# A change to a kernel

A Trainium2 kernel in raw Bass. Each change is traced through the code before it is run; then its result is given, and at the end why.

## The inputs

From the reference program:

~~~python
D_MODEL = 1024
BATCH = 1
SEQ = 512
DEPTH = 2
CHUNK = 64
MIX_WIDTH = D_MODEL
ATT_HEADS = 8
ATT_HEAD_DIM = 64
ATT_WIDTH = ATT_HEADS * ATT_HEAD_DIM
LEFT_CHUNKS = 8
BAND = (LEFT_CHUNKS + 1) * CHUNK
REL_CLIP = 256
RET_HEADS = 4
RET_HEAD_DIM = 128
RET_WIDTH = RET_HEADS * RET_HEAD_DIM
SPLIT_WIDTHS = (ATT_WIDTH, ATT_WIDTH, ATT_WIDTH, ATT_WIDTH,
                RET_WIDTH, RET_WIDTH, RET_WIDTH, RET_WIDTH)
IN_WIDTH = sum(SPLIT_WIDTHS)
EPS = 1e-6
ROPE_BASE = 10000.0
NEG_INF = -1e30
DEPTH_2 = 1
D_MIX = D_MODEL
N_MIXERS = 4
GROUP_W = D_MIX // N_MIXERS
HEAD_DIM = 64
N_HEADS_GROUP = GROUP_W // HEAD_DIM
QK_SCALE = HEAD_DIM ** -0.5
POOL_WINDOWS = (2, 4, 8, 16)
POOL_CH = GROUP_W // len(POOL_WINDOWS)
MAX_WINDOW = 16
RWKV_DECAY_LORA = 64
RWKV_A_LORA = 64
RWKV_GATE_LORA = 128
RWKV_COLS = 3 * GROUP_W + RWKV_DECAY_LORA + RWKV_A_LORA + RWKV_GATE_LORA
RWKV_GN_EPS = 64e-5
GLA_GATE_LORA = 16
GLA_GATE_TAU = 16.0
GLA_COLS = 4 * GROUP_W + GLA_GATE_LORA
def setup_inputs(seed=0):
    out = dict(first_inputs(seed))
    for name, value in second_inputs(seed + 1).items():
        if name != "x":
            out[name + "_2"] = value
    return out
def setup_inputs(seed=0):
    import zlib
    import numpy as np
    out = dict(_drawn_inputs(seed))
    spreads = {}
    factors = {'rel_bias': 6.771,
     'pool_b_2': 8.0,
     'rwkv_w2_2': 2.879,
     'rwkv_k_k_2': 15.825,
     'rwkv_ln_w_2': 2.683,
     'rwkv_ln_b_2': 29.314}
    for name, (base, spread) in spreads.items():
        noise = np.random.default_rng([zlib.crc32(name.encode()), seed]).standard_normal(out[name].shape)
        drawn = base * np.exp(spread * noise) if base else spread * noise
        out[name] = __import__('jax').numpy.asarray(drawn.astype(out[name].dtype))
    for name, factor in factors.items():
        out[name] = (out[name] * factor).astype(out[name].dtype)
    return out
~~~

## The kernel

This version passes the check below. Parts that the changes do not touch are left out, as marked.

~~~python
import itertools
import math
from contextlib import ExitStack
import concourse.bass as bass
import numpy as np
from concourse import mybir
F32 = mybir.dt.float32
F32R = mybir.dt.float32r
I32 = mybir.dt.int32
ALU = mybir.AluOpType
ACT = mybir.ActivationFunctionType
AX_X = mybir.AxisListType.X
# ... lines 13 to 26 left out
G = 256
# ... lines 28 to 38 left out
FFN_NORM, MIX_NORM, LAST_NORM = (2, 4), 3, 6
MID_NORM = FFN_NORM[0]
GAINS = ("gain0", "gain1", "final norm_ffn1", "norm_mix", "norm_ffn2", "final_gain", "norm_final")
NEXT_NORM = {0: 1, 1: MID_NORM, 2: MIX_NORM, 3: 4, 4: LAST_NORM}
BEFORE_NORM = {b: a for a, b in NEXT_NORM.items()}
TIME_BEFORE = {1: 0, 2: 1, MIX_NORM: 2, 4: MIX_NORM, LAST_NORM: 4}
ATT_STEPS = [(j, q) for j in range(ATT_HEADS // 2) for q in range(TT)]
OUT_PIECES = ((0, 2), (2, 4), (4, 6), (6, 7), (7, 8))
# ... lines 47 to 63 left out
for _sem, _names in (
        ("rwkv operands by T", "sigma in,a gate in,gate out,key norm,key turned,bonus in,tokA turned,tokB turned"),
        ("rwkv operands by S", "rwkv tanh,rwkv sigmoid,sigma,a gate,g tok,key squares,key spread,rwkv exps,rwkv fades,bonus,tokA,tokB,"
                               "rwkv own,X preset,XT preset"),
        ("rwkv operands by V", "key floored,key scaled,sigma summed,sigma before,rE,rwkv landed,rwkv mixed"),
        ("inverse by T", "AT product,X product,A_ak product,Gv product,M_rk product,M_rb product,W1 product,"
                         "W2T product,X step,XT step,Pm product"),
        ("inverse by V", "X made,AT,X,XT made,A_ak,M_rk,M_rb,W2T"),
        ("inverse by S", "Pm,Gv,W1")):
    SHARED_BY.update((_name, _sem) for _name in _names.split(","))
class Signals:
    def __init__(self, nc, ctx, known):
        self.nc, self.ctx, self.known = nc, ctx, known
        self.sems, self.count, self.at, self.bank = {}, {}, {}, {}
    def sem(self, name):
        if self.known is None:
            name = "counting"
        if name not in self.sems:
            self.sems[name] = self.ctx.enter_context(self.nc.semaphore(name.replace(" ", "_")))
        return self.sems[name]
    def loads(self, name):
        self.count.setdefault(name, 0)
        return self.sem(name)
    def of(self, name, *key):
        if self.known is None:
            return self.sem(name), 1
        name, value = self.known[(name, *key)]
        return self.sem(name), value
class Engine:
    def __init__(self, e, signals):
        self.e, self.signals, self.last, self.seen = e, signals, None, {}
    def up(self, name, *key, by=1):
        s, sem = self.signals, SHARED_BY.get(name, name)
        s.count[sem] = s.count.get(sem, 0) + by
        s.at[(name, *key)] = self.last = (sem, s.count[sem])
        return s.sem(sem), by
    def mark(self, name, *key):
        if self.last:
            self.signals.at[(name, *key)] = self.last
    def before(self):
        return self.signals.sem(self.last[0]), self.last[1]
    def wait_ge(self, sem, value):
# ... lines 106 to 111 stand in the diff
        product = lambda g: [t["w_tok"][n, g, u] for u in range(4)]
        order += [t["w_rot"][n, f] for f in range(8)] + product(0) + product(1) + product(2)
        order += [t["w_qk"][n, f] for f in QK_ORDER] + [t["w_ag"][n, f] for f in range(4)]
        order += [t["w_out"][n, g, half, pair] for g, half, pair in OUT_STEPS]
    def feed_forward(which):
        units = [t["w_ffn_in"][which, f] for f in range(2 * FT)]
        return units + [t["w_ffn_out"][which, f][:, a:min(a + UNIT, D_FF)]
                        for f in range(KT) for a in range(0, D_FF, UNIT)]
    def mixer_tiles(*tiles):
        return [t["w_mix_f"][f] for f in tiles]
    def mixer_group(g):
        return [t["w_mix_tok"][g, u] for u in range(4)]
    order += feed_forward(0)
    order += mixer_tiles(0, 1)
    order += mixer_tiles(10, 12, 11, 13) + mixer_group(0)
    order += [t["w_mix_ga"]] + mixer_tiles(14, 16, 15, 17)
    values, projections = mixer_group(1), mixer_tiles(*range(2, 10))
    order += values[0:3] + [projections[0], values[3]] + projections[1:]
    order += [t["w_mix_out"][f] for f in range(KT)] + [t["w_mix_out_rwkv"][u] for u in range(2)]
    return order + feed_forward(1)
class Region:
    def __init__(self, nc, names, at, end):
        self.nc, self.names, self.at, self.end = nc, names, -(-at // 32) * 32, end
    def room(self, name, *shape, dt=F32):
        self.names[name] = self.names.get(name, 0) + 1
        size = -(-int(np.prod(shape)) * 4 // 32) * 32
        assert self.at + size <= self.end, (name, self.at + size, self.end)
        h = self.nc.alloc_sbuf_tensor_at(f"sb_{name}_{self.names[name]}", [P, *shape], dt, offset=self.at)
        self.at += size
        return h[(slice(None),) * (1 + len(shape))]
class Memory:
    def __init__(self, nc, ctx):
        names = {}
        region = lambda at, end: Region(nc, names, at, end)
        stay = region(nc.sbuf_base, nc.sbuf_usable_end // 32 * 32)
        end = stay.end
        self.x = stay.room("x", KT, SEQ)
        self.raw = stay.room("raw", RAW, UNIT)
# ... lines 150 to 157 left out
        self.inv_rms = stay.room("inv_rms", SEQ)
        self.inv_rms_t = stay.room("inv_rms_t", TT)
# ... lines 160 to 163 left out
        self.cos, self.sin = stay.room("cos", SEQ), stay.room("sin", SEQ)
        self.weighed_sum, self.inv_mid = self.cos, self.sin
# ... lines 166 to 173 left out
    def layer(self, region, phase_at, end, first):
# ... lines 175 to 186 left out
        m.rot = r.room("rot", 4, SEQ)
# ... lines 188 to 207 left out
    def mixers(self, region, rotary_at, xg_at, phase_at, end):
# ... lines 209 to 211 left out
        m.rows = r.room("rows", 2, G)
        m.lora = r.room("lora", 2, G)
        m.gla_w2 = r.room("gla_w2", G)
# ... lines 215 to 217 left out
        m.y_tok = {name: r.room(f"y_{name}", TT, G) for name in ("hgrn", "rwkv", "gla")}
# ... lines 219 to 247 left out
        kept_at = end - 4 * TT * G
        m.g_tok = region(kept_at, end).room("g_tok", TT, G)
# ... lines 250 to 259 left out
        m.W1 = region(at_AT, kept_at).room("W1", TT, G)
        r = region(y_at, kept_at)
        m.y_high = r.room("y_high", KT, SEQ, dt=F32R)
        m.offset = r.room("offset", TT, G)
# ... lines 264 to 266 left out
        m.U = flat(m.kkE).rearrange("p (a b) -> p a b", b=G)
# ... lines 268 to 301 left out
def over_tiles(ap, n=TT):
    return ap.unsqueeze(1).to_broadcast([P, n, ap.shape[-1]])
# ... lines 304 to 309 left out
    both = bass.AP(left.tensor, left.offset, [list(left.ap[0]), [2 * size, n], [right.offset + size - left.offset, 2],
                                              [1, size]])
# ... lines 312 to 320 left out
def landed(name, t):
    by_vector = name not in ("rg", "v") and (name != "av" or t % 2)
    return name + (" landed by V" if by_vector else " landed by S")
def squares_by(norm):
    return "squares added" if norm == 0 else "squares pooled"
def tensor_engine(e, s, mem, units):
    p, of, bank = Engine(e, s), s.of, s.bank
    banks, x = mem.banks, mem.x
    emptied, held, turn, used = [None] * BANKS, set(), [0], [0]
    def take(key, freed_by):
        i = turn[0] % BANKS
        while i in held:
            turn[0] += 1
            i = turn[0] % BANKS
        turn[0] += 1
        if emptied[i]:
            p.wait_ge(*of(*emptied[i]))
        bank[key], emptied[i] = i, freed_by
        return i
# ... lines 340 to 396 left out
                    a = (mem.xg_high[:, k, blk(t)], mem.xg_low[:, k, blk(t)])
                    last = three_passes(banks[i][:, :], a, (high[:, c], low[:, c]), k == 0, k == KT - 1)
                    step += 1
                    if step == 8:
                        last.then_inc(*p.up("weights used", n))
                    elif step % (8 // pieces) == 0:
                        yield
            if u < KT // 2 - 1:
                yield
        p.mark(name, key)
        for i in out:
            held.discard(i)
        yield
    def rms_norm(n):
        rms_sums(n)
        rms_spread(n)
    def rms_sums(n):
        p.wait_ge(*of(squares_by(n), n, KT - 1))
        i = take(("rms", n), ("rms root", n))
        for t in range(TT):
            e.matmul(banks[i][:, t:t + 1], mem.square_sum[:, blk(t)], mem.ones[:, 0:1], start=True,
                     stop=True).then_inc(*p.up("rms", n))
    def spread(i, column, *signal):
        for t in range(TT):
            made = e.matmul(banks[i][:, blk(t)], column[:, t:t + 1].to_broadcast([P, P]), mem.ident, start=True, stop=True)
        made.then_inc(*p.up(*signal))
    def rms_spread(n):
        i = take(("rms spread", n), ("rms ready", n))
        p.wait_ge(*of("rms side", n))
        spread(i, mem.inv_rms_t, "rms spread", n)
    def last_norm():
        n = LAST_NORM
        i = take(("rms", n), None)
        sums = ((("squares pooled", n, KT - 2), mem.square_sum), (("square", n, KT - 1), mem.square[:, (KT - 1) % 2, :]))
        for k, (made, squares) in enumerate(sums):
            p.wait_ge(*of(*made))
            for t in range(TT):
# ... lines 434 to 442 stand in the diff
        p.wait_ge(*of("squares weighed", KT - 1))
        i = take(("rms", n), ("mid scaled",))
        for k, sums in enumerate((mem.square_sum, mem.weighed_sum)):
            for t in range(TT):
                at = 4 * k + t
                e.matmul(banks[i][:, at:at + 1], sums[:, blk(t)], mem.ones[:, 0:1], start=True,
                         stop=True).then_inc(*p.up("rms", n))
    def mid_spread():
        i = take(("mid spread",), ("mid ready",))
        p.wait_ge(*of("mid scaled"))
        spread(i, mem.mid_roots[:, 0, :], "mid spread")
        i = take(("rms spread", MID_NORM), ("rms ready", MID_NORM))
        p.wait_ge(*of("rms side", MID_NORM))
        spread(i, mem.inv_rms_t, "rms spread", MID_NORM)
    def output_product(n, n_units, k_tiles, rhs, made):
        for f in range(KT):
            feature_major(("out", n, f), ("out added", n, f), n_units, k_tiles, rhs, made)
    def xg_low(n):
        return lambda k: ("xg low", n, k)
    def layer(n):
        m = mem.layers[n]
        p.mark("TensorE at", "layer", n)
        def projected(name, f, *freed_by):
            feature_major((name, n, f), freed_by, 1, KT, xg, xg_low(n))
        for f in range(8):
            name = "rq" if f < 4 else "rk"
            projected(name, f % 4, "rotated", n, name, f % 4 // 2)
            if f == 2:
                rms_sums(n)
            elif f == 3:
                rms_spread(n)
        for _ in token_major("rv", n, 1, n):
            pass
        def ret_scores(pair, j):
            width = (TT - j) * P
            out = [banks[take(("ret scores", n, 2 * pair + k, j), ("decayed", n, 2 * pair + k, j))][:, 0:width]
                   for k in range(2)]
# ... lines 480 to 488 left out
        def ret_values(h):
            i = take(("ret values", n, h), ("ret normed", n, h))
# ... lines 491 to 542 left out
        def turn_inverses(j):
            i = take(("inverses", n, j), ("inverse rows", n, j))
            p.wait_ge(*of("inverses spread", n, j))
# ... lines 546 to 608 left out
    def keep_busy(n):
        i = take(("unread", turn[0]), None)
        for _ in range(n):
            e.matmul(banks[i][:, :], mem.ones, mem.inv_rms, start=True, stop=True)
    def mixers():
# ... lines 614 to 619 left out
        rms_norm(n)
# ... lines 621 to 626 left out
        def linear_attention(name, fill):
# ... lines 628 to 638 left out
            def scores(n):
                size, x2 = ORDER[n], m.E2[n % 2]
                p.wait_ge(*of("factors", name, n))
                if size <= 64:
                    two = [take(("pairs", name, n, k), ("pairs taken", name, n, k)) for k in range(2)]
                    for g in range(2):
                        for t in range(TT):
                            for k, i in enumerate(two):
                                et, at = x2[64 * k:64 * k + 64, g, blk(t)], g * G + t * 64
# ... lines 648 to 676 left out
            for half in range(2):
# ... lines 678 to 681 left out
                for t in (2 * half, 2 * half + 1):
                    for h in HEADS:
# ... lines 684 to 691 left out
                        at = (t % 2) * G + h * 64
# ... lines 693 to 722 left out
        def operand_steps():
# ... lines 724 to 736 left out
            for half in range(2):
                i = take(("gate out", half), ("g tok", half))
                p.wait_ge(*of("rwkv sigmoid"))
                for j in range(2):
                    group(banks[i][:, j * G:(j + 1) * G], [(m.mixed[:, 7, blk(2 * half + j)], m.lora[:, 1, :])],
                          "gate out", half)
            for f in range(2):
                i = take(("key turned", f), ("key scaled", f))
                p.wait_ge(*of("key spread"))
# ... lines 746 to 769 left out
    def inverse(m):
# ... lines 771 to 815 left out
        def side_products():
            for two in HEAD_PAIRS:
                gram("A_ak", two, m.kI, m.kkE)
                yield
                for h in two:
                    v_cols = slice(G + h * 64, G + (h + 1) * 64)
# ... lines 822 to 874 left out
    def recurrence(m):
# ... lines 876 to 899 left out
        for c in range(n_chunks):
# ... lines 901 to 918 left out
            if c < n_chunks - 1:
                i = take(("S step", c), ("S", c + 1))
                p.wait_ge(*of("U", c))
                for f in range(2):
                    lo, hi = blk(f), slice(G + f * P, G + (f + 1) * P)
                    group(banks[i][:, lo], [(m.tokA[r, t, hi], m.tokB[r, t, hi]),
                                            (m.tokB[r, t, lo], m.U[r, t, lo])], "S step", c)
            if c % 2 == 1:
                p.wait_ge(*of("U", c))
                p.wait_ge(*of("M_rb", 3))
                for h in HEADS:
                    v_cols, o_cols = slice(G + h * 64, G + (h + 1) * 64), slice(h * 64, (h + 1) * 64)
# ... lines 931 to 971 left out
def vector_engine(e, s, mem, units):
    v, of, x = Engine(e, s), s.of, mem.x
    done, used = [0], [0]
    def bank(*key):
        return mem.banks[s.bank[key]]
    def tt(out, a, b, op, *signal):
        v.wait_ge(*v.before())
        e.tensor_tensor(out, a, b, op).then_inc(*v.up(*signal))
# ... lines 980 to 998 left out
    STEP = ("VectorE step",)
    def fence(*key):
        v.mark("VectorE at", *key)
        for name in ("TensorE at", "ScalarE at", "GpSimdE at"):
            if s.known and (name, *key) in s.known:
                v.wait_ge(*of(name, *key))
    def split_through(end):
        while done[0] < min(end, len(units)):
            n = done[0]
            done[0] += 1
            width, slot = units[n].shape[-1], n % SPLIT
            v.wait_ge(*of("weights high", n))
            tt(mem.w_low[:, slot, 0:width], mem.raw[:, n % RAW, 0:width],
               mem.w_high[:, slot, 0:width].bitcast(F32), ALU.subtract, "weights split", n)
    def use(n=1):
        for _ in range(n):
            split_through(used[0] + SPLIT)
            used[0] += 1
    def xg_low(norm, f):
        v.wait_ge(*of("xg high", norm, f))
        stt(mem.xg_low[:, f, :], x[:, f, :], mem.col(GAINS[norm], f), mem.xg_high[:, f, :].bitcast(F32),
            ALU.mult, ALU.subtract, "xg low", norm, f)
    def sum_squares(norm):
        split_through(used[0] + SPLIT)
        for f in range(1, KT):
            v.wait_ge(*of("square", norm, f))
            tt(mem.square_sum, mem.square_sum, mem.square[:, f % 2, :], ALU.add, "squares added", norm, f)
    def rms_norm(n):
        v.mark("VectorE at norm", n)
        v.wait_ge(*of("rms root", n))
        recip(mem.inv_rms_t, mem.inv_rms_t, "rms side", n)
    def weigh(f):
        v.wait_ge(*of("square", LAST_NORM, f))
        ts(x[:, f, :], x[:, f, :], mem.col(GAINS[LAST_NORM], f), None, ALU.mult, ALU.bypass, *STEP)
    def last_norm():
        n = LAST_NORM
        weigh(KT - 1)
        v.wait_ge(*of("rms root", n))
# ... lines 1037 to 1043 stand in the diff
    def weigh_square(f):
        v.wait_ge(*of("square", MID_NORM, f))
        if f:
            stt(mem.weighed_sum, mem.square[:, f % 2, :], mem.mid_weight[:, f:f + 1], mem.weighed_sum, ALU.mult,
                ALU.add, "squares weighed", f)
        else:
            ts(mem.weighed_sum, mem.square_sum, mem.mid_weight[:, 0:1], None, ALU.mult, ALU.bypass,
               "squares weighed", 0)
    def mid_norm():
        n, (inv_mid, squares, inv_ffn) = MID_NORM, (mem.mid_roots[:, k, :] for k in range(3))
        v.mark("VectorE at norm", n)
        v.wait_ge(*of("mid root"))
        recip(inv_mid, inv_mid, *STEP)
        tt(squares, inv_mid, inv_mid, ALU.mult, *STEP)
        tt(squares, bank("rms", n)[:, TT:2 * TT], squares, ALU.mult, "mid scaled")
        v.wait_ge(*of("rms root", n))
        recip(inv_ffn, inv_ffn, *STEP)
        tt(mem.inv_rms_t, inv_mid, inv_ffn, ALU.mult, "rms side", n)
    def layers_normed(f):
        v.wait_ge(*of("mid ready"))
        stt(x[:, f, :], x[:, f, :], mem.col("final_gain", f), mem.inv_mid, ALU.mult, ALU.mult, *STEP)
    def rounded_low(low, value, high, *key):
        v.wait_ge(*of("y high", *key))
        tt(low, value, high.bitcast(F32), ALU.subtract, "y low", *key)
    def added(n, f, factor):
        v.wait_ge(*of("out", n, f))
        stt(x[:, f, :], bank("out", n, f)[:, :], factor, x[:, f, :], ALU.mult, ALU.add, "out added", n, f)
    def output_product(n, n_units, factor):
        for f in range(KT):
            use(n_units)
            added(n, f, factor)
            if NEXT_NORM[n] != LAST_NORM:
                xg_low(NEXT_NORM[n], f)
            elif f:
                weigh(f - 1)
    def rotary_tables():
        m = mem.layers[0]
        TWO_PI = 2 * math.pi
        part1 = 6.28125
        part2 = round((TWO_PI - part1) * 2 ** 21) / 2 ** 21
        part3 = TWO_PI - part1 - part2
        v.wait_ge(*v.before())
        e.tensor_copy(m.pos_f, m.positions).then_inc(*v.up(*STEP))
        ts(m.angle, m.pos_f, mem.col("inv_freq", 0), None, ALU.mult, ALU.bypass, *STEP)
        ts(m.turns, m.angle, 1.0 / TWO_PI, ROUND, ALU.mult, ALU.add, *STEP)
        ts(m.turns, m.turns, ROUND, None, ALU.subtract, ALU.bypass, *STEP)
        for part in (part1, part2, part3):
            stt(m.angle, m.turns, -part, m.angle, ALU.mult, ALU.add, *STEP)
        ts(m.angle, m.angle, math.pi * (1 - 1e-7), -math.pi * (1 - 1e-7), ALU.min, ALU.max, "angle")
# ... lines 1093 to 1103 stand in the diff
            tt(t1, bank(*a)[:, :], cos, ALU.mult, *STEP)
            v.wait_ge(*of(*b))
            tt(t2, bank(*b)[:, :], sin, ALU.mult, *STEP)
            tt(out[:, 2 * pair, :], t1, t2, ALU.subtract, *STEP)
            tt(t1, bank(*b)[:, :], cos, ALU.mult, *STEP)
            tt(t2, bank(*a)[:, :], sin, ALU.mult, *STEP)
            tt(out[:, 2 * pair + 1, :], t1, t2, ALU.add, "rotated", n, name, pair)
        use()
        v.wait_ge(*of("rms ready", n))
        v.wait_ge(*of("rotary"))
        tt(cos, mem.cos, mem.inv_rms, ALU.mult, *STEP)
        tt(sin, mem.sin, mem.inv_rms, ALU.mult, *STEP)
        for name in ("rq", "rk"):
            for pair in range(2):
                rotate(name, pair)
                use()
        def product(name, pieces):
            for u in range(KT // 2):
                use()
                for piece in range(pieces):
                    if u == KT // 2 - 1 and piece == pieces - 1:
                        for t in range(TT):
                            if landed(name, t) == name + " landed by V":
                                v.wait_ge(*of(name, n))
                                ts(m.tok[name][:, t, :], bank(name, n, t)[:, :], mem.inv_rms_t[:, t:t + 1], None,
                                   ALU.mult, ALU.bypass, landed(name, t), n, t)
                    yield
        for _ in product("rv", 1):
            pass
        offs = [0, 512, 896, 1152]
        def ret_scores(pair, j):
            width = (TT - j) * P
            v.wait_ge(s.loads("decays"), 16 * (n + 1))
            for h in (2 * pair, 2 * pair + 1):
                v.wait_ge(*of("ret scores", n, h, j))
                tt(m.att[:, h, offs[j]:offs[j] + width], bank("ret scores", n, h, j)[:, 0:width],
                   m.decays[:, h, 0:width], ALU.mult, "decayed", n, h, j)
        def ret_inverse(h):
# ... lines 1142 to 1150 left out
        def queries(f):
            out = m.qT[:, f, :] if f < 4 else m.kT[:, f - 4, :]
            v.wait_ge(*of("qk", n, f))
            stt(out, bank("qk", n, f)[:, :], -ATT_DIM ** -0.5 if f < 4 else 1.0, mem.inv_rms, ALU.mult, ALU.mult,
# ... lines 1155 to 1163 left out
        def filler():
# ... lines 1165 to 1169 left out
            for f in range(4):
# ... lines 1171 to 1173 left out
                tt(m.feat["ag"][:, f, :], bank("ag", n, f)[:, :], mem.inv_rms, ALU.mult, "ag scaled", n, f)
# ... lines 1175 to 1240 left out
    def feed_forward(w):
# ... lines 1242 to 1244 left out
        (mid_norm() if n == MID_NORM else rms_norm(n))
        for f in range(FT):
# ... lines 1247 to 1251 left out
            v.wait_ge(*of("rms ready", n))
            tt(m.gate[:, b, :], bank("gate", w, f)[:, :], mem.inv_rms, ALU.mult, "gate scaled", w, f)
            v.wait_ge(*of("up", w, f))
            tt(m.up[:, b, :], bank("up", w, f)[:, :], mem.inv_rms, ALU.mult, "up scaled", w, f)
# ... lines 1256 to 1260 left out
    def mixers():
# ... lines 1262 to 1264 left out
        rms_norm(n)
        memset(m.p_in[:, :, 0:m.pad], 0.0, *STEP)
        tt(small[:, 168:170], mem.columns("pool_b"), mem.columns("pool_scale"), ALU.mult, "pool shift")
        v.wait_ge(*of("rms ready", n))
        for f in range(2):
            v.wait_ge(*of("pool in", f))
            tt(m.p_in[:, f, m.pad:], bank("pool in", f)[:, :], mem.inv_rms, ALU.mult, "pool in landed", f)
        def linear_attention(name, fill, mix):
# ... lines 1273 to 1304 left out
            for h in HEADS:
                v.wait_ge(*of("near product", name, h))
                tt(tiles(m.near[:, near_slot(h), :]), tiles(bank("near", name, h)[:, :]), over_tiles(mem.ident), ALU.mult,
# ... lines 1308 to 1331 left out
            def finish():
                squares = groups_of(flat(k2 if name == "hgrn" else mem.square), G)
                v.wait_ge(*of("mixed landed", name, 1))
                tt(squares, y, y, ALU.mult, *STEP)
                width = G if name == "hgrn" else 64
                n_norms = TT * G // width
# ... lines 1338 to 1344 left out
                tt(y, y, v2[:, :, G:], ALU.mult, "y made", name)
# ... lines 1346 to 1360 left out
        for f in range(2):
            use()
            v.wait_ge(*of("hgrn q", f))
            tt(q2[:, f, :], bank("hgrn q", f)[:, :], mem.inv_rms, ALU.mult, "hgrn q landed", f)
            use()
            v.wait_ge(*of("hgrn k", f))
            tt(k2[:, f, :], bank("hgrn k", f)[:, :], mem.inv_rms, ALU.mult, "hgrn k landed", f)
# ... lines 1368 to 1376 left out
        def gla_steps():
# ... lines 1378 to 1380 left out
            tt(m.ga[0:16, :], bank("gla a", 0)[0:16, :], mem.inv_rms[0:16, :], ALU.mult, "gla a landed")
# ... lines 1382 to 1385 left out
            for f in range(2):
                use()
                v.wait_ge(*of("gla q", f))
                stt(q2[:, f, :], bank("gla q", f)[:, :], 0.125, mem.inv_rms, ALU.mult, ALU.mult, "gla q landed", f)
# ... lines 1390 to 1392 left out
                tt(k2[:, f, :], bank("gla k", f)[:, :], mem.inv_rms, ALU.mult, "gla k landed", f)
# ... lines 1394 to 1407 left out
        def rwkv_steps():
            for f in range(8):
# ... lines 1410 to 1414 left out
                tt(shifted, bank("rwkv", f)[:, :], mem.inv_rms, ALU.mult, "rwkv landed", f)
# ... lines 1416 to 1472 left out
    def inverse(m, finish_gla):
        fence("inverse")
        def masked(what, out, h, mask):
            v.wait_ge(*of(what + " product", h))
            tt(chunks(out), chunks(bank(what, h)[:, 0:TT * CHUNK]), over_tiles(mask), ALU.mult, what, h)
        def first_pairs(what, ap, h, mask, *signal):
            v.wait_ge(*of(what + " product", h))
            v.wait_ge(*v.before())
            e.copy_predicated(chunks(ap), over_tiles(mask).bitcast(I32),
# ... lines 1482 to 1525 left out
    def recurrence(m):
# ... lines 1527 to 1549 left out
        def finish_tile(t):
# ... lines 1551 to 1563 left out
            v.wait_ge(*of("gate ready"))
# ... lines 1565 to 1568 left out
            rounded_low(m.y_low[part], tiles(bank("turned y", "rwkv", t)[:, 0:G]), m.y_high[part], "rwkv", t)
# ... lines 1570 to 1572 left out
        for c in range(n_chunks):
            t, r = c // 2, slice(64 * (c % 2), 64 * (c % 2) + 64)
            if c:
                v.wait_ge(*of("carried", c))
                tt(m.U[r, t, :], bank("carried", c)[r, 0:G], m.W1[r, t, :], ALU.add, "U", c)
            next(filler)
            if c < n_chunks - 1:
                v.wait_ge(*of("S step", c))
                tt(m.S1, tiles(bank("S step", c)[:, 0:G]), m.S, ALU.add, *STEP)
# ... lines 1582 to 1622 left out
def scalar_engine(e, s, mem, units, t):
    a, of, x = Engine(e, s), s.of, mem.x
    done, used = [0], [0]
    def bank(*key):
        return mem.banks[s.bank[key]]
    def act(out, in_, *signal, func=ACT.Identity, scale=1.0, bias=0.0, accum=None):
        if a.last:
            a.wait_ge(*a.before())
        e.activation(out, in_, func, bias=bias, scale=scale, accum_out=accum).then_inc(*a.up(*signal))
# ... lines 1632 to 1641 left out
            width = units[n].shape[-1]
            a.wait_ge(s.loads(f"weights {n % RAW}"), 16 * (n // RAW + 1))
            if n >= SPLIT:
                a.wait_ge(*of("weights used", n - SPLIT))
            act(mem.w_high[:, n % SPLIT, 0:width], mem.raw[:, n % RAW, 0:width], "weights high", n)
    def use(n=1):
        for _ in range(n):
            split_through(used[0] + SPLIT)
            used[0] += 1
    def x_made(norm, f):
        if norm == 0:
            a.wait_ge(s.loads(f"x load {f}"), 16)
        else:
            a.wait_ge(*of("out added", BEFORE_NORM[norm], f))
    def xg_high(norm, f):
        x_made(norm, f)
        if norm:
            a.wait_ge(*of("xg read", norm - 1))
        if norm == MID_NORM:
            a.wait_ge(*of("mid gain"))
        act(mem.xg_high[:, f, :], x[:, f, :], "xg high", norm, f, scale=mem.col(GAINS[norm], f))
    def square(norm, f):
        before = TIME_BEFORE.get(norm)
        x_made(norm, f)
        if before is not None:
            if f == 0:
                a.wait_ge(*of("rms", before))
            elif f == 1:
                a.wait_ge(*of(squares_by(before), before, KT - 1))
            if f == 2 or before == MID_NORM:
                a.wait_ge(*of("rms spread", before))
        if f > 2:
            a.wait_ge(*of(squares_by(norm), norm, f - 2))
            if norm == MID_NORM:
                a.wait_ge(*of("squares weighed", f - 2))
        act(mem.square[:, f % 2, :] if f else mem.square_sum, x[:, f, :], "square", norm, f, func=ACT.Square)
    def sum_squares(norm):
# ... lines 1679 to 1690 stand in the diff
        a.wait_ge(*of("VectorE at norm", n))
        act(inv_mid, bank("rms", n)[:, 0:TT], "mid root", func=ACT.Sqrt, scale=1.0 / D, bias=EPS)
        a.wait_ge(*of("mid scaled"))
        act(inv_ffn, squares, "rms root", n, func=ACT.Sqrt, scale=1.0 / D, bias=EPS)
        a.wait_ge(*of("rms spread", n))
        act(mem.inv_rms, bank("rms spread", n)[:, :], "rms ready", n)
        a.wait_ge(*of("mid spread"))
        act(mem.inv_mid, bank("mid spread")[:, :], "mid ready")
    def added(n, f):
        if NEXT_NORM[n] != LAST_NORM:
            xg_high(NEXT_NORM[n], f)
        square(NEXT_NORM[n], f)
    def last_root():
# ... lines 1704 to 1709 stand in the diff
        for f in range(KT):
            use(n_units)
            added(n, f)
    def rotary_tables():
        m = mem.layers[0]
        a.wait_ge(*of("angle"))
        act(mem.sin, m.angle, *STEP, func=ACT.Sin)
        act(m.turns, m.angle, *STEP, func=ACT.Abs)
        act(mem.cos, m.turns, "rotary", func=ACT.Sin, scale=-1.0, bias=math.pi / 2)
    def layer(n):
# ... lines 1720 to 1728 stand in the diff
                use()
                for piece in range(pieces):
                    if u == KT // 2 - 1 and piece == pieces - 1:
                        for i in range(TT):
                            if landed(name, i) == name + " landed by S":
                                a.wait_ge(*of(name, n))
                                a.wait_ge(*of("rms side", n))
                                act(m.tok[name][:, i, :], bank(name, n, i)[:, :], landed(name, i), n, i,
                                    scale=mem.inv_rms_t[:, i:i + 1],
                                    func=ACT.Silu if name == "rg" else ACT.Identity)
                    yield
        for _ in product("rv", 1):
            pass
        def ret_values(h):
            stat = 64 + 12 * h
            ss, root, inv = (small[:, stat + 4 * k:stat + 4 * k + 4] for k in range(3))
            values = bank("ret values", n, h)
            a.wait_ge(*of("ret values", n, h))
            for q in range(TT):
                act(mem.square[:, 1, blk(q)], values[:, blk(q)], *STEP, func=ACT.Square, accum=ss[:, q:q + 1])
            act(root, ss, "ret root", n, h, func=ACT.Sqrt, scale=1.0 / RET_DIM, bias=EPS)
            a.wait_ge(*of("ret inverse", n, h))
            for q in range(TT):
                act(m.tok["rv"][:, q, blk(h)], values[:, blk(q)], "ret normed", n, h, scale=inv[:, q:q + 1])
        beside = itertools.chain(product("rg", 2), product("av", 1))
        for kind, *at in RET_STEPS:
            next(beside)
            if kind == "v":
                ret_values(*at)
        for _ in beside:
            pass
        use(2)
        def turn_output(i):
            part = (slice(None), slice(None), blk(i))
            a.wait_ge(*of("turned y", n, i))
            act(m.ret_high[part], tiles(bank("turned y", n, i)[:, :]), "ret high", n, i)
        def filler():
# ... lines 1766 to 1789 left out
        def spread_inverses(j):
# ... lines 1791 to 1794 left out
            act(heads(m.inverse), small[:, at:at + 8].unsqueeze(2).to_broadcast([P, 8, 64]), "inverses spread", n, j)
# ... lines 1796 to 1837 left out
    def feed_forward(w):
# ... lines 1839 to 1841 left out
        (mid_norm() if n == MID_NORM else rms_norm(n))
# ... lines 1843 to 1850 left out
    def mixers():
# ... lines 1852 to 1854 left out
        rms_norm(n)
        def linear_attention(name, fill):
# ... lines 1857 to 1891 left out
            for half in range(2):
                a.wait_ge(*of("mixed", name, half))
                act(m.y_tok[name][:, 2 * half:2 * half + 2, :], groups_of(bank("mixed", name, half)[:, :], G),
                    "mixed landed", name, half, scale=0.125 if name == "hgrn" else 1.0)
            def finish():
                width = G if name == "hgrn" else 64
                ms = small[:, 128:128 + TT * G // width]
# ... lines 1899 to 1901 left out
        def bend_gate(name):
            gate = m.operands[name][3][:, :, G:]
            a.wait_ge(*of(landed("v", TT - 1), name, TT - 1))
            act(gate, gate, "gate bent", name, func=ACT.Sigmoid if name == "hgrn" else ACT.Silu)
        def value_steps(name):
            for u in range(KT // 2):
                use()
                if u == KT // 2 - 1:
                    a.wait_ge(*of("v", name))
                    for i in range(TT):
                        act(m.operands[name][3][:, i, :], bank("v", name, i)[:, :], "v landed by S", name, i,
                            scale=mem.inv_rms_t[:, i:i + 1])
# ... lines 1914 to 1970 left out
        def operand_steps():
# ... lines 1972 to 1984 left out
            act(heads(flat(m.kI)), small[:, 176:192].unsqueeze(2).to_broadcast([P, 16, 64]), "key spread")
            yield
            for half in range(2):
                a.wait_ge(*of("gate out", half))
                act(m.g_tok[:, 2 * half:2 * half + 2, :], groups_of(bank("gate out", half)[:, :], G),
# ... lines 1990 to 2012 left out
        def preset(name, out, behind):
            a.wait_ge(*(of(behind, "gla", len(ORDER) - 1) if name == "X" else of(behind, "gla", 1)))
            for h in HEADS:
                act(chunks(out[:, h, :]), over_tiles(mem.table("chunk_ident")), name + " preset")
# ... lines 2017 to 2060 left out
    def recurrence(m):
# ... lines 2062 to 2079 left out
        def tile_high(i):
            part = (slice(None), slice(6, 8), blk(i))
            a.wait_ge(*of("turned y", "rwkv", i))
            act(m.y_high[part], tiles(bank("turned y", "rwkv", i)[:, 0:G]), "y high", "rwkv", i)
        filler = output_parts()
        n_chunks = SEQ // CHUNK
        for c in range(n_chunks):
            if c < n_chunks - 1:
                if c >= 2:
                    a.wait_ge(*of("S", c - 1))
                for f in range(2):
                    act(m.fades[c % 2][:, f, :], mem.table("same_head"), "faded", c,
                        scale=m.eB[:, f, 64 * c + 63:64 * c + 64])
            next(filler)
            i = c // 2
            if c % 2 == 1:
                a.wait_ge(*of("rwkv out", i))
                act(m.y_tok["rwkv"][:, i, :], bank("rwkv out", i)[:, 0:G], "rwkv out landed", i)
            else:
                if i >= 2:
                    tile_high(i - 2)
                if i >= 1:
                    tile_root(i - 1)
            next(filler)
        tile_high(TT - 2)
        tile_root(TT - 1)
        for _ in filler:
            pass
        tile_high(TT - 1)
        for f in range(KT):
            if f % 4 == 0:
                use()
            xg_high(NEXT_NORM[MIX_NORM], f)
            square(NEXT_NORM[MIX_NORM], f)
    a.wait_ge(*of("ones"))
    act(mem.small[:, 250:251], mem.ones[:, 0:1], *STEP)
    for f in range(KT):
        e.dma_start(x[:, f, :], t["xT"][:, f, :]).then_inc(s.loads(f"x load {f}"), 16)
    a.wait_ge(s.loads("columns"), 16)
    split_through(1)
    for f in range(KT):
        xg_high(0, f)
    sum_squares(0)
    layer(0)
    layer(1)
    feed_forward(0)
    mixers()
# ... lines 2127 to 2133 stand in the diff
    STEP = ("GpSimdE step",)
    def tt(out, a, b, op, *signal):
        if g.last:
            g.wait_ge(*g.before())
        e.tensor_tensor(out, a, b, op).then_inc(*g.up(*signal))
    def fence(*key):
        g.mark("GpSimdE at", *key)
        for name in ("TensorE at", "VectorE at", "ScalarE at"):
            if s.known and (name, *key) in s.known:
                g.wait_ge(*of(name, *key))
    def pool_squares(norm):
        for f in range(1, KT - (norm == LAST_NORM)):
            g.wait_ge(*of("square", norm, f))
            if norm == MID_NORM and f == 1:
                g.wait_ge(*of("squares weighed", 0))
            tt(mem.square_sum, mem.square_sum, mem.square[:, f % 2, :], ALU.add, "squares pooled", norm, f)
    def layer(n):
        m = mem.layers[n]
        fence("layer", n)
        g.wait_ge(*of("rms ready", n))
        if n == 0:
            g.wait_ge(*of("rotary"))
        e.dma_start(m.decays, t["decays"]).then_inc(s.loads("decays"), 16)
        def load_strip(h):
            slot = s.loads(f"strip {h % 4}")
            e.dma_start(m.strips[:, h % 4, :], t["strips"][n, h]).then_inc(slot, 16)
            g.wait_ge(slot, 16 * (2 * n + h // 4 + 1))
            e.memset(m.strips[0:64, h % 4, 448:512], NEG_INF).then_inc(*g.up("strip", n, h))
        g.wait_ge(*of("rotated", n, "rk", 1))
        for h in range(4):
            load_strip(h)
        gate = m.tok["rg"]
        for i in range(TT):
            g.wait_ge(*of(landed("rg", i), n, i))
            g.wait_ge(*of("ret normed", n, RET_HEADS - 1))
            tt(gate[:, i, :], gate[:, i, :], m.tok["rv"][:, i, :], ALU.mult, "ret gated", n, i)
        for h in range(4, 8):
            g.wait_ge(*of("biased", n, h - 4, TT - 1))
# ... lines 2172 to 2196 left out
        g.wait_ge(*of("key floored"))
        tt(norms, norms, root, ALU.pow, "key inverse")
        inverse(m)
        recurrence(m)
    def inverse(m):
        fence("inverse")
        def below(size, h):
            tt(chunks(m.CT[:, h % 2, :]), chunks(m.AT[:, h, :]), over_tiles(mem.chunk_pairs(size)), ALU.mult,
               "below", size, h)
        for h in range(2):
            g.wait_ge(*of("AT", h))
            below(2, h)
        for size in (2, 4, 8, 16, 32):
            for h in HEADS:
                g.wait_ge(*of("Pm product", size, h))
                if h < 2:
                    g.wait_ge(*of("AT", h + 2))
                    below(size, h + 2)
                elif size < 32:
                    below(2 * size, h - 2)
        bonus = mem.small[:, 112:128]
        g.wait_ge(*of("y made", "gla"))
        g.wait_ge(*of("tokB", TT - 1))
        g.wait_ge(*of("bonus"))
        for i in range(TT):
            tt(heads(m.offset[:, i, :]), heads(m.tokB[:, i, G:]),
               bonus[:, 4 * i:4 * i + 4].unsqueeze(2).to_broadcast([P, 4, 64]), ALU.mult, *STEP)
        tt(m.offset, m.offset, over_tiles(m.rows[:, 1, :]), ALU.add, *STEP)
        tt(m.offset, m.offset, m.g_tok, ALU.mult, *STEP)
        tt(m.g_tok, m.g_tok, over_tiles(m.rows[:, 0, :]), ALU.mult, "gate ready")
    def recurrence(m):
        fence("recurrence")
        pool_squares(NEXT_NORM[MIX_NORM])
    e.dma_start(mem.shared, t["shared"]).then_inc(s.loads("shared tables"), 16)
    e.dma_start(mem.layers[0].positions, t["positions"]).then_inc(s.loads("shared tables"), 16)
    layer(0)
    layer(1)
# ... lines 2234 to 2239 stand in the diff
        if n >= RAW:
            q.wait_ge(*of("weights split", n - RAW))
        e.dma_start(mem.raw[:, n % RAW, 0:units[n].shape[-1]], units[n]).then_inc(s.loads(f"weights {n % RAW}"), 16)
    load_unit(0)
    e.dma_start(mem.cols, t["cols"]).then_inc(s.loads("columns"), 16)
    q.wait_ge(s.loads("x load 1"), 16)
    load_unit(1)
    q.wait_ge(s.loads(f"x load {KT // 2}"), 16)
# ... lines 2248 to 2254 stand in the diff
    with ExitStack() as ctx:
        values, names = known or (None, ())
        s = Signals(nc, ctx, values)
        for name in names:
            s.sem(name)
        mem, units = Memory(nc, ctx), unit_order(t)
        block = ctx.enter_context(nc.Block())
        block.tensor(lambda e: tensor_engine(e, s, mem, units))
        block.vector(lambda e: vector_engine(e, s, mem, units))
        block.scalar(lambda e: scalar_engine(e, s, mem, units, t))
        block.gpsimd(lambda e: gpsimd_engine(e, s, mem, t))
        block.sync(lambda e: sync_engine(e, s, mem, units, t))
    return s.at, list(s.count)
def constants():
    f32 = np.float32
    shared = np.zeros((P, N_SHARED), f32)
    shared[:, 0:128] = np.eye(P)
    lin = np.linspace(0.0, 1.0, RET_DIM // 2, dtype=f32)
    inv_freq = np.tile((f32(1.0) / np.power(f32(10000.0), lin)).astype(f32), 2)
    j, i = np.arange(P)[:, None], np.arange(SEQ)[None, :]
    decays = np.zeros((P, RET_HEADS, SEQ), f32)
    for h in range(RET_HEADS):
        log_g = np.log1p(-(2.0 ** (-5.0 - h)))
        decays[:, h] = np.where(i // CHUNK >= j // CHUNK, RET_DIM ** -0.5 * np.exp(np.abs(i - j) * log_g), 0)
    r, c = np.arange(P)[:, None], np.arange(P)[None, :]
    mixer = np.zeros((P, N_MIXER), f32)
    def put(name, a):
        at, n = MIXER[name]
        mixer[:, at:at + n] = a.reshape(a.shape[0], n)
    put("same_head", (r // 64 == c // 64).astype(f32))
    row, col = r % CHUNK, np.arange(CHUNK)[None, :]
    put("before", (row < col).astype(f32))
    put("upto", (row <= col).astype(f32))
    pair = lambda m, s, t: ((s // (2 * m) == t // (2 * m)) & (s // m % 2 == 0) & (t // m % 2 == 1))
    put("pairs", np.stack([pair(m, r, c) for m in LEVELS], 1).astype(f32))
    put("pairs_ts", pair(1, col, row).astype(f32))
    put("chunk_pairs", np.stack([pair(m, row, col) for m in LEVELS[1:]], 1).astype(f32))
# ... lines 2292 to 2297 left out
def layouts(inputs):
# ... lines 2299 to 2341 left out
    out["rows"] = np.stack([np.broadcast_to(a[k][0], (P, G)) for k in
# ... lines 2343 to 2361 left out
~~~

## The check

Each version is built for the chip and then run in the instruction-level simulator with its race detector on. The run must end, and the outputs must be finite and agree with the reference within bounds. A version can fail by a data race, a semaphore race, a deadlock, NaN or inf, wrong values, a read of memory that it has not written, or a refusal by the build. The simulator fills memory that was never written with NaN and refuses most reads of bytes that still belong to an earlier tile. The race detector takes semaphore waits and drains, with what follows from them, as order. Queue order serves between TensorE's matmuls and transposes, except in the row-tile case below; on another engine it does not order a compute instruction's write after an earlier compute instruction's read, whatever the distance. It also counts as data races, when nothing orders them, two engines on one PSUM bank and 32-partition quadrant, reads included; two matmuls from different row tiles of one tiling mode into one bank and quadrant; and two Pool instructions in which different Q7 cores both read or both write the same 16 partitions, the cores being counted from each operand's start partition. A wait on an engine's compute instruction covers its earlier compute instructions. Most reads of SBUF or PSUM bytes last written under another tensor's name are refused, padding included.

## Change 1, to the kernel above

~~~diff
--- before.py
+++ after.py
@@ -106,6 +106,9 @@
         if value > self.seen.get(sem.name, 0):
             self.seen[sem.name] = value
             self.e.wait_ge(sem, value)
+SHARED_PIECE = 4
+def normed(f):
+    return "normed by G" if f == SHARED_PIECE else "normed"
 def unit_order(t):
     order = []
     for n in range(2):
@@ -434,9 +437,9 @@
                 last = e.matmul(banks[i][:, t:t + 1], squares[:, blk(t)], mem.ones[:, 0:1], start=k == 0 and t == 0,
                                 stop=k == 1, skip_group_check=True)
         last.then_inc(*p.up("rms", n))
-        i = take(("rms spread", n), None)
         p.wait_ge(*of("rms side", n))
-        spread(i, mem.inv_rms_t, "rms spread", n)
+        for copy in ("rms spread", "rms spread again"):
+            spread(take((copy, n), None), mem.inv_rms_t, copy, n)
     def mid_sums():
         n = MID_NORM
         p.wait_ge(*of("squares pooled", n, KT - 1))
@@ -1037,7 +1040,8 @@
         recip(mem.inv_rms_t, mem.inv_rms_t, "rms side", n)
         v.wait_ge(*of("rms spread", n))
         for a, b in OUT_PIECES:
-            tt(x[:, a:b, :], x[:, a:b, :], over_tiles(bank("rms spread", n)[:, :], b - a), ALU.mult, "normed", a)
+            if a != SHARED_PIECE:
+                tt(x[:, a:b, :], x[:, a:b, :], over_tiles(bank("rms spread", n)[:, :], b - a), ALU.mult, "normed", a)
     def mid_columns():
         tt(mem.mid_gain, mem.columns("final_gain"), mem.columns("norm_ffn1"), ALU.mult, "mid gain")
         tt(mem.mid_weight, mem.columns("final_gain"), mem.columns("final_gain"), ALU.mult, *STEP)
@@ -1093,11 +1097,13 @@
     def layer(n):
         m, small = mem.layers[n], mem.small
         fence("layer", n)
-        use(3)
-        rms_norm(n)
-        cos, sin, t1, t2 = (m.rot[:, k, :] for k in range(4))
+        use(3 if n else 1)
         if n == 0:
             rotary_tables()
+        rms_norm(n)
+        if n == 0:
+            use(2)
+        cos, sin, t1, t2 = (m.rot[:, k, :] for k in range(4))
         def rotate(name, pair):
             out, a, b = m.feat[name], (name, n, 2 * pair), (name, n, 2 * pair + 1)
             v.wait_ge(*of(*a))
@@ -1679,12 +1685,16 @@
         split_through(used[0] + SPLIT)
         for f in range(KT):
             square(norm, f)
-    def rms_norm(n):
+    def rms_root(n):
         a.wait_ge(*of("rms", n))
         a.wait_ge(*of("VectorE at norm", n))
         act(mem.inv_rms_t, bank("rms", n)[:, 0:TT], "rms root", n, func=ACT.Sqrt, scale=1.0 / D, bias=EPS)
+    def rms_ready(n):
         a.wait_ge(*of("rms spread", n))
         act(mem.inv_rms, bank("rms spread", n)[:, :], "rms ready", n)
+    def rms_norm(n):
+        rms_root(n)
+        rms_ready(n)
     def mid_norm():
         n, (inv_mid, squares, inv_ffn) = MID_NORM, (mem.mid_roots[:, k, :] for k in range(3))
         a.wait_ge(*of("rms", n))
@@ -1704,6 +1714,8 @@
         n = LAST_NORM
         a.wait_ge(*of("rms", n))
         act(mem.inv_rms_t, bank("rms", n)[:, 0:TT], "rms root", n, func=ACT.Sqrt, scale=1.0 / D, bias=EPS)
+        a.wait_ge(*of("rms spread again", n))
+        act(mem.inv_rms, bank("rms spread again", n)[:, :], "rms ready", n)
     def output_product(n, n_units):
         if NEXT_NORM[n] == LAST_NORM:
             act(mem.small[:, 250:251], mem.ones[:, 0:1], *STEP, func=ACT.Sqrt)
@@ -1720,9 +1732,10 @@
         m, small = mem.layers[n], mem.small
         fence("layer", n)
         use(3)
-        rms_norm(n)
+        rms_root(n)
         if n == 0:
             rotary_tables()
+        rms_ready(n)
         use(5)
         def product(name, pieces):
             for u in range(KT // 2):
@@ -2127,7 +2140,7 @@
     feed_forward(1)
     last_root()
     for f, end in OUT_PIECES[1::2]:
-        a.wait_ge(*of("normed", f))
+        a.wait_ge(*of(normed(f), f))
         e.dma_start(t["outT"][:, f:end, :], x[:, f:end, :]).then_inc(s.loads("out stored"), 16)
 def gpsimd_engine(e, s, mem, t):
     g, of = Engine(e, s), s.of
@@ -2234,6 +2247,10 @@
     feed_forward(0)
     mixers()
     feed_forward(1)
+    g.wait_ge(*of("rms ready", LAST_NORM))
+    for a, b in OUT_PIECES:
+        if a == SHARED_PIECE:
+            tt(mem.x[:, a:b, :], mem.x[:, a:b, :], over_tiles(mem.inv_rms, b - a), ALU.mult, "normed by G", a)
 def sync_engine(e, s, mem, units, t):
     q, of, x = Engine(e, s), s.of, mem.x
     def load_unit(n):
@@ -2248,7 +2265,7 @@
     for n in range(2, len(units)):
         load_unit(n)
     for f, end in OUT_PIECES[0::2]:
-        q.wait_ge(*of("normed", f))
+        q.wait_ge(*of(normed(f), f))
         e.dma_start(t["outT"][:, f:end, :], x[:, f:end, :]).then_inc(s.loads("out stored"), 16)
     q.wait_ge(s.loads("out stored"), 16 * len(OUT_PIECES))
 def build(nc, t, known):
~~~

### Trace

1. The hunks, in order.
- `SHARED_PIECE = 4` and `normed(f)`: a new semaphore name "normed by G" for piece a = 4, that is `x[:, 4:6, :]`.
- TensorE `last_norm`: `take` moves behind the "rms side" wait; two spreads, into two banks, signals "rms spread" and "rms spread again", both with `freed_by` None.
- VectorE `last_norm`: skips piece (4, 6).
- VectorE `layer`: for n = 0 the order becomes `use(1)`, `rotary_tables()`, `rms_norm(0)`, `use(2)`; n = 1 keeps `use(3)`, `rms_norm(1)`.
- ScalarE `rms_norm` splits into `rms_root` and `rms_ready`.
- ScalarE `last_root`: new copy of bank "rms spread again" into `mem.inv_rms`, signal ("rms ready", 6).
- ScalarE `layer`: `rms_root`, `rotary_tables`, `rms_ready`.
- ScalarE stores wait on `normed(f)`.
- GpSimd tail: waits ("rms ready", 6), multiplies `x[:, 4:6]` by `mem.inv_rms`.
- SP stores wait on `normed(f)`.

2. Stores. `OUT_PIECES[0::2]` is (0,2), (4,6), (7,8) on SP; `[1::2]` is (2,4), (6,7) on ScalarE. SP waits ("normed",0), ("normed by G",4), ("normed",7). VectorE now counts "normed" 1, 2, 3, 4 for a = 0, 2, 6, 7; GpSimd counts "normed by G" 1. Every key waited on is raised, each semaphore by one engine. Five stores still meet `16 * len(OUT_PIECES)` = 80.

3. Banks in `last_norm`. With TT = 4 and eight banks, `take` gives "rms" bank r, "rms spread" r+1, "rms spread again" r+2. Could the new take hit a bank still being read? The preceding takes are ("out", 4, f) for f = 0..7, so r, r+1, r+2 are the banks of f = 0, 1, 2, and `p.wait_ge(*of(*emptied[i]))` waits on ("out added", 4, 2) for the new one. After each token-major product `held.discard(i)` releases that product's banks; what `feature_major` does with `held` is left out. VectorE reads r+1, ScalarE reads r then r+2. The Trainium skill, PSUM — Partial Sum Buffer, counts two engines on one bank and quadrant as a collision, reads included; here the readers sit on different banks. TensorE writes r+2 while VectorE may read r+1: again different banks. ScalarE's read of r+2 follows `a.wait_ge(*of("rms spread again", n))`, raised on the last of the four matmuls. Each matmul has `start=True, stop=True` on its own 128 columns and nothing accumulates, so cleared bits cost nothing.

4. Moving `take` behind the "rms side" wait only swaps two waits on TensorE; both still precede the first spread matmul. Both spreads read `mem.inv_rms_t` after VectorE's `recip(..., "rms side", n)`, and nothing writes it later.

5. ScalarE's new write of `mem.inv_rms`. Who read the old value (norm 4)? VectorE in `feed_forward(1)`: "gate scaled" and "up scaled". The chain is: those reads, then VectorE's later `recip` raising ("rms side", 6), TensorE's wait on it, "rms spread again", ScalarE's wait. A wait on a compute instruction covers the engine's earlier compute instructions, so the reads are ordered. TensorE's `keep_busy` also reads `mem.inv_rms`. Its call sites are left out. A call before the spreads is covered by "rms spread again"; the printed `last_norm` holds no call after them. No earlier instruction raises ("rms ready", 6): the old `last_root` had none, so the key is fresh, and ScalarE remains the one engine raising that name.

6. GpSimd's access to `x[:, 4:6, :]`. Earlier writers: `added(4, f)` and `weigh(f)` on VectorE. In `output_product(4)`, `weigh(f - 1)` runs for f = 1..7, so `weigh(4)` follows `added(4,5)` and `weigh(5)` follows `added(4,6)`; `weigh(7)` opens `last_norm`, before `recip`. The chain "rms side" → "rms spread again" → ("rms ready", 6) → `g.wait_ge(*of("rms ready", LAST_NORM))` orders all of these before GpSimd. Earlier readers: ScalarE `square(6, 4)` and `square(6, 5)` precede the "rms ready" act on the same engine and are covered by that wait. VectorE meanwhile writes `x[:, 0:4]` and `x[:, 6:8]`, disjoint bytes. The value is x · gain · inverse rms, from a second spread of the same `inv_rms_t` as VectorE's, copied through Identity with scale 1.0 and bias 0.0.

7. GpSimd legality and neighbours. All three operands are in SBUF, fp32, starting at partition 0; the skill's GPSIMD Engine Reference rules out PSUM, which the copy avoids. Shapes: `x[:, 4:6, :]` is [128, 2, 512]; `over_tiles(mem.inv_rms, 2)` is [128, 2, 512]. The same broadcast form appears in GpSimd's `tt(m.offset, m.offset, over_tiles(m.rows[:, 1, :]), ...)`. That page warns that consecutive Pool instructions are no barrier between cores; `tt` opens with `g.wait_ge(*g.before())`, which waits on the previous signalled instruction, and every operand maps core k to the same 16 partitions. `x` and `inv_rms` are read under their own names.

8. Layer 0, deadlock. New VectorE order: by the end of `use(1)` units 0..SPLIT−1 are split, each behind "weights high" from ScalarE; ScalarE's own `use(3)` comes first in its `layer`. Then `rotary_tables` raises "angle" with no cross-engine wait in the printed lines. Then `rms_norm(0)` marks "VectorE at norm", now resolving to "angle". ScalarE `rms_root(0)` waits on ("rms", 0) and that mark. TensorE raises ("rms", 0) after `projected` f = 0, 1, 2, using units 0, 1, 2. Does TensorE need splits that VectorE now delays? The value of SPLIT is left out; `use(1)` covers 0..SPLIT−1 and `use(2)` adds SPLIT and SPLIT+1. For SPLIT ≥ 3 unit 2 is split before the root wait. For SPLIT = 2 it would not be. `w_high` slots of UNIT width with RAW and SPLIT unseen cannot be counted here, so this stays open. ScalarE's `use(3)` needs "weights used" of units 0 and 1 only (n − SPLIT for n up to SPLIT+1), both split by the end of `use(1)`. After "rms side", TensorE's `rms_spread(0)` follows f = 3, whose unit is split by `use(2)` at the latest for SPLIT ≥ 2; `use(2)` waits only on highs already made. ScalarE's `rotary_tables` needs "angle", raised earlier; `rms_ready(0)` needs "rms spread". No cycle for SPLIT ≥ 3.

9. Layer 0, data. The positions load: VectorE's `tensor_copy(m.pos_f, m.positions)` has only `v.wait_ge(*v.before())` printed; a wait on "shared tables" would sit in the left-out VectorE start. Previously the copy followed "rms root", hence TensorE's `rms_sums`; whether TensorE had waited for both "shared tables" loads by then is left out, as is `columns`, which `xg_low` reaches through ScalarE's `a.wait_ge(s.loads("columns"), 16)`. On ScalarE, `act(m.turns, m.angle, ...)` follows `a.wait_ge(*of("angle"))`, which covers VectorE's reads of `turns`. VectorE still waits on both ("rms ready", n) and "rotary" before `cos` and `sin`; GpSimd does too. Delayed `w_low` writes for SPLIT and SPLIT+1 follow "weights high", itself behind "weights used".

10. Weighing. No printed line gives a fault. The riskiest new access is GpSimd's read-modify-write of `x[:, 4:6, :]`, closed by `g.wait_ge(*of("rms ready", LAST_NORM))` through the chain of step 6. The open points are the value of SPLIT and the unseen wait for `positions`, both possible and neither shown. The forecast is a pass.

Verdict before the run: it passes the check (chance of passing: 80 in 100).

### Result

The version passed the check. It also gave the right result on a Trainium2 chip.

## Why change 1 passed

A near version failed with a data race:

~~~text
PsumBankConflict: PSUM bank conflict (core 0): DVE READ(bank7) and the earlier Activation READ(bank7) both use PSUM bank 7, partitions 0-31, and nothing orders them: the earlier instruction is Activation instruction #894 and engine DVE is only synchronized with Activation instructions through #893.
Prior Instruction I-15214 : ACT Activation wait:S[rms_root]>=6 out=[dt.float32@sb_inv_rms_1_58_set:[[512, 128], [1, 512]]] in=[dt.float32@bank7_set:[[512, 128], [1, 512]], 0, 1, 0] func=ActivationFunctionType.Identity  update:S[rms_ready]++1
[cut]
~~~

From that version to this one:

~~~diff
--- before.py
+++ after.py
@@ -438,7 +438,7 @@
                                 stop=k == 1, skip_group_check=True)
         last.then_inc(*p.up("rms", n))
-        i = take(("rms spread", n), None)
         p.wait_ge(*of("rms side", n))
-        spread(i, mem.inv_rms_t, "rms spread", n)
+        for copy in ("rms spread", "rms spread again"):
+            spread(take((copy, n), None), mem.inv_rms_t, copy, n)
     def mid_sums():
         n = MID_NORM
@@ -1715,6 +1715,6 @@
         a.wait_ge(*of("rms", n))
         act(mem.inv_rms_t, bank("rms", n)[:, 0:TT], "rms root", n, func=ACT.Sqrt, scale=1.0 / D, bias=EPS)
-        a.wait_ge(*of("rms spread", n))
-        act(mem.inv_rms, bank("rms spread", n)[:, :], "rms ready", n)
+        a.wait_ge(*of("rms spread again", n))
+        act(mem.inv_rms, bank("rms spread again", n)[:, :], "rms ready", n)
     def output_product(n, n_units):
         if NEXT_NORM[n] == LAST_NORM:
~~~

The most exposed place is the last norm, which now has two consumers of the spread inverse rms. VectorE multiplies from `bank("rms spread", n)`, and ScalarE copies into `mem.inv_rms` for GpSimd, which has no PSUM access.

The deciding rule stands in the Trainium skill, PSUM — Partial Sum Buffer, and the message agrees with it: two engines on one bank and quadrant collide, reads against reads included.

In the near version both engines waited on ("rms spread", 6) and read one bank, with no wait between them. The message names the pair: a DVE read of bank7 and I-15214, the Identity activation from bank7 into `sb_inv_rms_1_58_set`. That activation is the copy in `last_root`. The DVE instruction is not printed; it is likely a "normed" multiply.

The line `spread(take((copy, n), None), mem.inv_rms_t, copy, n)` takes two banks, and ScalarE reads only `bank("rms spread again", n)`, behind its own signal.

The blamed copy also stands in `rms_ready`. There ScalarE is the one printed reader of that bank, and VectorE reads the SBUF copy after ("rms ready", n). In the earlier kernel `last_root` held no copy, so VectorE read the last bank alone.

The near version on the chip: not run.

The trace in hindsight. The forecast was right. Step 3 decided it: VectorE reads r+1 while ScalarE reads r+2, the separation that the near version lacked. Step 6 closed GpSimd's access to `x[:, 4:6, :]`. Step 3's mapping of banks to f = 0, 1, 2 rested on left-out lines of `feed_forward` and `feature_major`; step 5 rested on unseen `keep_busy` calls. Steps 8 and 9 left SPLIT and the wait for `positions` open. The pass settles both for the check: no deadlock, and no unordered read of `positions`.

To carry over. When a change gives a PSUM result a second reader on another engine, check that the two reads fall on different banks or quadrants, or that a wait orders one after the other; a shared wait on the producer does not order the readers.
